# A change to a kernel

A Trainium2 kernel in raw Bass. Each change is traced through the code before it is run; then its result is given, and at the end why.

## The inputs

From the reference program:

~~~python
D_MODEL = 1024
BATCH = 1
SEQ = 512
DEPTH = 2
CHUNK = 64
HEAD_DIM = 64
ROPE_THETA = 10000.0
RMS_EPS = 1e-6
A_Q_HEADS = 8
A_KV_HEADS = 2
A_WINDOW = 128
A_WINDOW_CHUNKS = A_WINDOW // CHUNK
B_HEADS = 4
B_LEFT_CHUNKS = 8
REL_CLIP = 128
C_HEADS = 4
C_BLOCK = 128
D_FF = 2816
CONV_WIDTH = 3
A_Q = A_Q_HEADS * HEAD_DIM
A_KV = A_KV_HEADS * HEAD_DIM
B_HD = B_HEADS * HEAD_DIM
C_HD = C_HEADS * HEAD_DIM
IN_SPLITS = [A_Q, A_KV, A_KV, B_HD, B_HD, B_HD, C_HD, C_HD, C_HD, C_HEADS]
N_IN = sum(IN_SPLITS)
N_BRANCH = 3
kernel_name = "hybrid_gated_swa_chunkrel_fox_convglu"
_drawn_inputs = setup_inputs
def setup_inputs(seed: int = 0) -> dict:
    key = jax.random.key(seed)
    ks = jax.random.split(key, 20)
    f32 = jnp.float32
    def nrm(k, shape, scale):
        return jax.random.normal(k, shape, f32) * scale
    L = DEPTH
    return {
        "x": nrm(ks[0], (BATCH, SEQ, D_MODEL), 1.0),
        "norm1_g": 1.0 + nrm(ks[1], (L, D_MODEL), 0.02),
        "w_in": nrm(ks[2], (L, D_MODEL, N_IN), D_MODEL ** -0.5),
        "b_f": 3.0 + nrm(ks[3], (L, C_HEADS), 0.5),
        "sinks": nrm(ks[4], (L, A_Q_HEADS), 0.5),
        "rel_bias": nrm(ks[5], (L, B_HEADS, 2 * REL_CLIP + 1), 0.1),
        "w_gate": nrm(ks[6], (L, D_MODEL, N_BRANCH * D_MODEL), D_MODEL ** -0.5),
        "b_gate": nrm(ks[7], (L, N_BRANCH * D_MODEL), 0.02),
        "w_br_a": nrm(ks[8], (L, A_Q, D_MODEL), A_Q ** -0.5),
        "w_br_b": nrm(ks[9], (L, B_HD, D_MODEL), B_HD ** -0.5),
        "w_br_c": nrm(ks[10], (L, C_HD, D_MODEL), C_HD ** -0.5),
        "w_out": nrm(ks[11], (L, D_MODEL, D_MODEL), D_MODEL ** -0.5),
        "norm2_g": 1.0 + nrm(ks[12], (L, D_MODEL), 0.02),
        "w_up": nrm(ks[13], (L, D_MODEL, 2 * D_FF), D_MODEL ** -0.5),
        "conv_w": nrm(ks[14], (L, CONV_WIDTH, 2 * D_FF), CONV_WIDTH ** -0.5),
        "conv_b": nrm(ks[15], (L, 2 * D_FF), 0.02),
        "w_down": nrm(ks[16], (L, D_FF, D_MODEL), D_FF ** -0.5),
        "final_g": 1.0 + nrm(ks[17], (D_MODEL,), 0.02),
    }
def setup_inputs(seed=0):
    import zlib
    import numpy as np
    out = dict(_drawn_inputs(seed))
    spreads = {}
    factors = {'norm1_g': 5.404,
     'sinks': 8.0,
     'rel_bias': 6.722,
     'b_gate': 8.0,
     'norm2_g': 2.786,
     'final_g': 2.873}
    for name, (base, spread) in spreads.items():
        noise = np.random.default_rng([zlib.crc32(name.encode()), seed]).standard_normal(out[name].shape)
        drawn = base * np.exp(spread * noise) if base else spread * noise
        out[name] = __import__('jax').numpy.asarray(drawn.astype(out[name].dtype))
    for name, factor in factors.items():
        out[name] = (out[name] * factor).astype(out[name].dtype)
    return out
~~~

## The kernel

This version passes the check below. Parts that the changes do not touch are left out, as marked.

~~~python
from contextlib import ExitStack
import concourse.bass as bass
import numpy as np
from concourse import mybir
F32 = mybir.dt.float32
F32R = mybir.dt.float32r
ACT = mybir.ActivationFunctionType
ALU = mybir.AluOpType
P = 128
L = 2
S = 512
D = 1024
C = D // P
T = S // P
HD = 64
Q_SCALE = HD ** -0.5
# ... lines 17 to 19 left out
REL_CLIP = 128
D_FF = 2816
FF = D_FF // P
HALVES = (12, 10)
NEG = -1e30
LOWEST = -3e38
RAW = 4
SPL = 2
SLOT = 8 * P
# ... lines 29 to 32 left out
MIX = WIN + GATES + WOUT
NMIX = len(MIX)
# ... lines 35 to 39 left out
Q_WIN = {0: 0, 1: 1, 2: 2, 3: 3, 6: 4, 7: 5, 12: 6, 13: 7}
K_WIN = {4: 0, 8: 1, 9: 2, 14: 3, 15: 4}
# ... lines 42 to 47 left out
STEPS = [(p, t, s) for p in range(PAIRS) for t in range(T) for s in range(2)]
# ... lines 49 to 86 left out
AHEAD, INSIDE, GMIX = groups_of_mixer()
NBANK = 4
# ... lines 89 to 110 left out
CONST_AT, CONST_COLS = {}, 0
# ... lines 112 to 120 left out
def width(step):
    p, t, _ = STEPS[step]
# ... lines 123 to 137 left out
    def __init__(self, sem, per_layer, head=0):
        self.sem, self.per_layer, self.head = sem, per_layer, head
    def at(self, layer, n):
        return layer * self.per_layer + (n + 1 + self.head)
def build(nc, A):
    with ExitStack() as ctx:
# ... lines 144 to 147 left out
        def sem(name):
            return ctx.enter_context(nc.semaphore(name))
# ... lines 150 to 160 left out
        rt = sb("rt", [P, S])
# ... lines 162 to 166 left out
        consts = sb("consts", [P, CONST_COLS])
# ... lines 168 to 174 left out
        gains = sb("gains", [P, (2 * L + 1) * C])
        conv = sb("conv", [P, L * 2 * FF * 4])
        small = sb("small", [P, 3 * C + 9])
# ... lines 178 to 181 left out
        stat = sb("stat", [P, 2, T])
# ... lines 183 to 188 left out
        rel_ext = nc.dram_tensor("rel_ext", [L * 4, 640], F32, kind="Internal").ap()
        rel_rows = nc.dram_tensor("rel_rows", [L, 4, P, S], F32, kind="Internal").ap()
        x_in = q[:, :, :].rearrange("p c s -> p (c s)").rearrange("p (t d) -> p t d", t=T)
        out_st = x_in
        ext = k[0:8, 0:2, :].rearrange("p c s -> p (c s)")
        relr = k[0:8, 2, 0:2 * REL_CLIP + 1]
# ... lines 195 to 201 left out
        HP = S + 2
        pads = q[:, :, :].rearrange("p c s -> p (c s)")[:, 0:4 * HP].rearrange("p (i s) -> p i s", i=4)
        hpad = [[pads[:, 2 * i + j, :] for j in range(2)] for i in range(2)]
        cv = [[k[:, 2 * i + j, :] for j in range(2)] for i in range(2)]
        th = [v[:, j].rearrange("p t d -> p (t d)") for j in range(2)]
        bank = [ps(f"dense{i}") for i in range(NBANK)]
        bank_s = [ps("scores0"), ps("scores1")]
        bank_t = ps("turned")
# ... lines 210 to 216 stand in the diff
        tab_in = sem("tab_in")
        small_in = sem("small_in")
        wf_in = sem("wf_in")
        relrow_in = sem("relrow_in")
        x_turned = sem("x_turned")
        w_hi = signal("w_hi", UNITS)
        w_lo = signal("w_lo", UNITS, RAW)
# ... lines 224 to 226 left out
        h_new = signal("h_new", 2 * C, C)
        hg_hi = signal("hg_hi", 2 * C, C)
        hg_lo = signal("hg_lo", 2 * C, C)
        sq_done = signal("sq_done", 2 * C, C)
        ssum_done = signal("ssum_done", 2 * C, C)
        ms = signal("ms", 2)
        rms = signal("rms", 2)
        rrms = signal("rrms", 2)
        diag_done = signal("diag_done", 2)
        rt_ps = signal("rt_ps", 2)
        rt_done = signal("rt_done", 2)
# ... lines 238 to 275 left out
        pad0 = signal("pad0", 1)
        tap2 = signal("tap2", 2 * FF)
        tap1 = signal("tap1", 2 * FF)
        tap0 = signal("tap0", 2 * FF)
        tanh = signal("tanh", FF)
        silu = signal("silu", FF)
        glu = signal("glu", FF)
        glu_hi = signal("glu_hi", FF)
# ... lines 284 to 290 stand in the diff
        def wait_alone(eng, name, sem_, value):
            eng.wait_ge(sem_, value)
            eng.sem_inc(past_wait[name], 1)
        def gain(row, m):
            return gains[:, dsl(row * C + m, 1)]
        def cpar(l, chunk, what):
            return conv[:, dsl(l * (2 * FF * 4) + chunk * 4 + what, 1)]
# ... lines 298 to 304 left out
        for n_, u_ in enumerate(MIX):
            for kind_, c_, g_ in AHEAD[n_]:
                freed[g_] = ({"v": v_done, "aug": aug, "rel": rel_m}[kind_], c_)
            for i_, g_ in enumerate(INSIDE[n_]):
                if u_[0] == "win":
                    freed[g_] = (rope_cos, u_[1]) if u_[1] in ROPE else (qkv, u_[1])
                elif u_[0] == "gate":
                    freed[g_] = (gate_x, u_[1] * C + u_[2])
                elif u_[0] == "proj":
                    e_ = u_[1] * C + 2 * u_[2] + i_
                    freed[g_] = (summed, e_) if u_[1] == 0 else (prod, e_ - C)
                else:
                    freed[g_] = (h_new, u_[1])
        block = ctx.enter_context(nc.Block())
        UP0 = (0, 2 * HALVES[0] + 2 * C)
        DOWN0 = (2 * HALVES[0], 2 * FF + 2 * C)
        PAIR0 = (0, HALVES[0])
        def down_order(half):
            u = 0
            for m4 in range(0, C, 4):
                for part in range(2):
                    for m in range(m4, m4 + 4):
                        yield u, m, part
# ... lines 328 to 338 stand in the diff
            w_br = [A["w_br_a"].rearrange("l (a c p) n -> l a p c n", a=2, p=HD),
                    A["w_br_b"].rearrange("l (c p) n -> l p c n", p=P),
                    A["w_br_c"].rearrange("l (c p) n -> l p c n", p=P)]
            w_up = A["w_up"].rearrange("l (c p) n -> l p c n", p=P)
            w_down = A["w_down"].rearrange("l (c p) n -> l p c n", p=P)
# ... lines 344 to 347 left out
            def load_mixer(l, n):
                u, s = MIX[n], raw_slot(n)
                wait_alone(sp, "sp", w_lo.sem, w_lo.at(l, n - RAW))
                here = dsl(l, 1)
                if u[0] == "win" and u[1] < A_PAIRS:
                    dst = slot(s, 0, P, P, SLOT)
                    for a in range(2):
                        col = (u[1] + A_PAIRS * a) * HD
                        sp.dma_start(dst[:, :, a * HD:(a + 1) * HD],
                                     one(w_in[here, :, :, col:col + HD])).then_inc(raw_in[s], 16)
                elif u[0] == "win":
                    sp.dma_start(slot(s, 0, P, P, SLOT),
# ... lines 360 to 375 left out
            def load_up(l, f, s, col):
                back = RAW if not isinstance(f, int) or f >= 2 else 2
                wait_alone(sp, "sp", w_lo.sem, w_lo.at(l, NMIX + f - back))
                sp.dma_start(slot(s, 0, P, P, SLOT),
                             one(w_up[dsl(l, 1), :, :, dsl(col, P)])).then_inc(raw_in[s], 16)
            def load_up_pair(l, half, j, jj):
                f = UP0[half] + 2 * j
                for i in range(2):
                    load_up(l, f + i, (2 * jj + i) % RAW, (i * FF + PAIR0[half] + j) * P)
            def load_down(l, half):
                part_k = HALVES[half] // 2
                for u, m, part in down_order(half):
                    f = DOWN0[half] + u
                    s = f % RAW
                    wait_alone(sp, "sp", w_lo.sem, w_lo.at(l, NMIX + f - RAW))
                    c0 = PAIR0[half] + part * part_k
                    sp.dma_start(slot(s, 0, P, P, part_k * P),
                                 one(w_down[dsl(l, 1), :, c0:c0 + part_k, m * P:(m + 1) * P])).then_inc(raw_in[s], 16)
            def load_layer_head(l):
                wait_alone(sp, "sp", scores.sem, scores.at(l, -1))
                sp.dma_start(tab[:, :, :], A["rotary"]).then_inc(tab_in, 16)
# ... lines 397 to 416 stand in the diff
                    with sp.Fori(1, HALVES[half] // 2) as it:
                        for jj in range(2):
# ... lines 419 to 425 stand in the diff
            sp.wait_ge(stored, 2 * T * 16)
        @block.tensor
        def _(pe):
            mm = nc.tensor.matmul
            pe.sem_inc(used.sem, used.head)
            pe.sem_inc(turned.sem, turned.head)
# ... lines 432 to 440 stand in the diff
                    last = nc.tensor.transpose(bank[c % 4][:, t * P:(t + 1) * P], x_in[:, t, c * P:(c + 1) * P],
                                               ident[:, :])
                last.then_inc(x_turned, 1)
            pe.wait_ge(h_new.sem, C)
            def split_mm(out, col, s, xhi, xlo, start, stop, m=P):
# ... lines 446 to 449 left out
            def bank_free(l, g):
                if g < NBANK:
                    pe.wait_ge(h_new.sem, h_new.at(l, g - NBANK))
# ... lines 453 to 455 left out
            def mean_squares(l, e, done):
                pe.wait_ge(ssum_done.sem, done)
                for t in range(T):
                    last = mm(bank_t[:, t:t + 1], ssum[:, t * P:(t + 1) * P], mean_col[:, :], start=True, stop=True)
                last.then_inc(ms.sem, 1)
            def spread_rt(l, e):
                pe.wait_ge(diag_done.sem, diag_done.at(l, e))
                mm(bank_t[:, :], ones[:, :], diag[:, :], start=True, stop=True).then_inc(rt_ps.sem, 1)
            def step_scores(l, i):
# ... lines 465 to 483 left out
                last = mm(b[:, 0:w], q[r, qc, t * P:(t + 1) * P], k[r, kc, k0:k0 + w], start=True, stop=not forget)
                if forget:
                    f = 32 * (2 * (p - A_PAIRS - B_PAIRS) + s)
                    last = mm(b[:, 0:w], tab[f:f + 2, 0, t * P:(t + 1) * P], tab[f:f + 2, 1, 0:w],
                              start=False, stop=True)
                last.then_inc(scores.sem, 1)
            def step_turn(l, i):
# ... lines 491 to 494 left out
                for j in range(width(i) // P):
                    last = nc.tensor.transpose(bank_t[:, j * P:(j + 1) * P], prob[i % 3][:, j * P:(j + 1) * P],
                                               ident[:, :])
                last.then_inc(turned.sem, 1)
            def step_pv(l, i):
# ... lines 500 to 507 left out
                for j in range(nk):
                    last = mm(bank_y[s * HD:(s + 1) * HD, t * P:(t + 1) * P],
# ... lines 510 to 519 left out
            def turn_v(l, c, out):
                pe.wait_ge(qkv.sem, qkv.at(l, [i for i in V_WIN if V_WIN[i] == c][0]))
                for t in range(T):
                    last = nc.tensor.transpose(out[:, t * P:(t + 1) * P], vt[:, t * P:(t + 1) * P], ident[:, :])
                return last
            def ahead(l, n):
                if n == F_AT:
                    pe.wait_ge(wf_lo_s.sem, wf_lo_s.at(l, 0))
                    pe.wait_ge(rt_done.sem, rt_done.at(l, 0))
                    for c in range(C):
                        mm(bank_t[0:4, :], wf_hi[:, c, :], hg[:, 0, c, :], start=c == 0, stop=False)
                        mm(bank_t[0:4, :], wf_hi[:, c, :], hg[:, 1, c, :], start=False, stop=False)
                        last = mm(bank_t[0:4, :], wf_lo[:, c, :], hg[:, 0, c, :], start=False, stop=c == C - 1)
# ... lines 533 to 536 left out
                for kind, c, g in AHEAD[n]:
                    bank_free(l, g)
                    if kind == "v":
                        last = turn_v(l, c, bank[g % 4])
# ... lines 541 to 557 left out
            def mixer_unit(l, n):
# ... lines 559 to 562 left out
                done = 0
                for i, (gi, col, xhi, xlo, start, stop) in enumerate(tiles):
# ... lines 565 to 572 left out
                    last = split_mm(bank[INSIDE[n][gi] % 4][:, :], col, s, xhi, xlo, start, stop)
# ... lines 574 to 581 left out
            def up_unit(l, s, bank_wait, b, first=False, mid=None):
                sig, e = bank_wait
                pe.wait_ge(sig.sem, sig.at(l, e))
                for c in range(C):
                    if first:
                        pe.wait_ge(hg_lo.sem, hg_lo.at(l, c))
                    last = split_mm(bank[b][:, :], c * P, s, hg[:, 0, c, :], hg[:, 1, c, :], c == 0, c == C - 1)
                    if mid is not None and c == 4:
                        mid()
                last.then_inc(used.sem, 1)
            def up_pair(l, half, j, jj, first):
                f = UP0[half] + 2 * j
                for i in range(2):
                    pe.wait_ge(w_lo.sem, w_lo.at(l, NMIX + f + i))
                    lead = first and half == 0
                    if not isinstance(j, int) or j >= 2:
                        before = (hp, 2 * (PAIR0[half] + j) + i - NBANK)
                    else:
                        before = (h_mid if half else h_new, C - NBANK + 2 * j + i)
                    up_unit(l, i, before, 2 * jj + i, first=lead and i == 0,
                            mid=(lambda: spread_rt(l, 1)) if lead and i == 1 else None)
                    if lead and i == 0:
                        mean_squares(l, 1, ssum_done.at(l, C - 1))
            def down(l, half):
                nk = HALVES[half] // 2
                for u, m, part in down_order(half):
                    f = DOWN0[half] + u
                    pe.wait_ge(w_lo.sem, w_lo.at(l, NMIX + f))
                    if part == 0 and m < NBANK:
                        pe.wait_ge(hp.sem, hp.at(l, 2 * (PAIR0[half] + HALVES[half]) - NBANK + m))
                    elif part == 0:
                        done = (h_mid.sem, h_mid.at(l, m - NBANK)) if half == 0 else (h_new.sem, h_new.at(l, C + m - NBANK))
                        pe.wait_ge(*done)
                    for c in range(nk):
                        ch = part * nk + c
                        if m == 0:
                            pe.wait_ge(glu_lo.sem, glu_lo.at(l, PAIR0[half] + ch))
                        last = split_mm(bank[m % 4][:, :], c * P, f % SPL, act2[:, ch, 0, :], act2[:, ch, 1, :],
                                        part == 0 and c == 0, part == 1 and c == nk - 1)
                    last.then_inc(used.sem, 1)
            with pe.Fori(0, L) as l:
                for n in range(NMIX):
                    ahead(l, n)
                    mixer_unit(l, n)
                    if n == 0:
                        mean_squares(l, 0, ssum_done.at(l, -1))
                for half in range(2):
                    for j in range(2):
                        up_pair(l, half, j, j, j == 0)
                    with pe.Fori(1, HALVES[half] // 2) as it:
                        for jj in range(2):
# ... lines 633 to 645 stand in the diff
                last.then_inc(t_fin, 1)
        @block.scalar
        def _(act):
            fn = nc.scalar.activation
            act.sem_inc(p_t.sem, p_t.head)
            act.sem_inc(gate_t.sem, gate_t.head)
            def split_hi(l, n, s, r, arrived, cols):
                act.wait_ge(raw_in[r], arrived)
                act.wait_ge(used.sem, used.at(l, n - SPL))
                fn(whi[:, s, 0:cols], raw[:, r, 0:cols], ACT.Copy).then_inc(w_hi.sem, 1)
            def split_hi_mixer(l, n):
                split_hi(l, n, n % SPL, raw_slot(n), raw_value(l, n), unit_cols(MIX[n]))
            def split_hi_ffn(l, f, r, cols):
                split_hi(l, NMIX + f, r % SPL, r, raw_value_ffn(l, f, r), cols)
            def norm_chunk(m, row, ready, free_sq):
                act.wait_ge(h_new.sem, ready)
                fn(hg[:, 0, m, :], h[:, m, :], ACT.Copy, scale=gain(row, m)).then_inc(hg_hi.sem, 1)
                if free_sq is not None:
                    act.wait_ge(ssum_done.sem, free_sq)
                fn(sq[m % 2][:, :], h[:, m, :], ACT.Square).then_inc(sq_done.sem, 1)
            def root(l, e):
                act.wait_ge(ms.sem, ms.at(l, e))
                fn(stat[:, 0, :], bank_t[:, 0:T], ACT.Sqrt, bias=eps).then_inc(rms.sem, 1)
# ... lines 669 to 674 stand in the diff
            def forget_logs(l):
                act.wait_ge(small_in, 16 * l + 16)
                act.wait_ge(f_x.sem, f_x.at(l, 0))
                fn(f_aux[0:4, :], f_lin[0:4, :], ACT.Abs, bias=small[0:4, 3 * C + 8:3 * C + 9]).then_inc(f_abs.sem, 1)
                act.wait_ge(f_abs.sem, f_abs.at(l, 0))
                fn(f_aux[0:4, :], f_aux[0:4, :], ACT.Exp, scale=-1.0).then_inc(f_exp.sem, 1)
                act.wait_ge(f_exp.sem, f_exp.at(l, 0))
                fn(f_aux[0:4, :], f_aux[0:4, :], ACT.Ln, bias=1.0).then_inc(f_log.sem, 1)
            def step_exp(l, i):
                p, _, s = STEPS[i]
                w, r = width(i), i % 4
                act.wait_ge(s_neg.sem, s_neg.at(l, i))
                if p < A_PAIRS:
                    head = p + A_PAIRS * s
                    fn(sink_e[:, r:r + 1], small[:, 3 * C + head:3 * C + head + 1], ACT.Exp, bias=nmx[:, r:r + 1])
                fn(prob[i % 3][:, 0:w], prob[i % 3][:, 0:w], ACT.Exp, bias=nmx[:, r:r + 1],
                   accum_out=sums[:, r:r + 1]).then_inc(s_exp.sem, 1)
            def step_copy(l, i):
# ... lines 693 to 695 left out
                fn(probT[i % 2][:, 0:w], bank_t[:, 0:w], ACT.Copy).then_inc(p_t.sem, 1)
            def branch_hi(l, p):
                act.wait_ge(pv.sem, pv.at(l, 8 * p + 7))
                fn(act2[:, p, 0, :], bank_y[:, :], ACT.Copy).then_inc(y_hi.sem, 1)
# ... lines 700 to 706 left out
            def rotate(l, n):
# ... lines 708 to 711 left out
                scale = Q_SCALE if n in Q_WIN else 1.0
                for r in range(4):
                    src, sign = (r + 1, -scale) if r % 2 == 0 else (r - 1, scale)
                    last = fn(rot[32 * r:32 * r + 32, :], bank[g % 4][32 * src:32 * src + 32, :], ACT.Copy, scale=sign)
                last.then_inc(rotated.sem, 1)
            def merged_hi(l, m):
                act.wait_ge(summed.sem, summed.at(l, 2 * C + m))
                fn(act2[:, MERGED_AT[m], 0, :], acc[m], ACT.Copy, scale=0.5).then_inc(m_hi.sem, 1)
            def after(l, n):
                u = MIX[n]
                if u[0] == "win" and u[1] in ROPE:
                    rotate(l, n)
                if u[0] == "gate":
                    e = u[1] * C + u[2]
                    if e == 0:
                        act.wait_ge(half_b.sem, half_b.at(l, 0))
                    act.wait_ge(gate_x.sem, gate_x.at(l, e))
                    t = tmp[u[2] % 2]
                    fn(t[:, :], t[:, :], ACT.Tanh, scale=0.5, bias=gate_b[:, e:e + 1]).then_inc(gate_t.sem, 1)
                if u[0] == "proj" and u[1] == 2:
                    for m in (2 * u[2], 2 * u[2] + 1):
                        merged_hi(l, m)
# ... lines 734 to 771 stand in the diff
                        split_hi_ffn(l, 0, 0, SLOT)
                    if n == 0:
                        act.wait_ge(wf_in, 16 * l + 16)
                        fn(wf_hi[:, :, :], wf[:, :, :], ACT.Copy).then_inc(wf_hi_s.sem, 1)
# ... lines 776 to 814 stand in the diff
            dve.sem_inc(w_lo.sem, w_lo.head)
            dve.sem_inc(s_max.sem, s_max.head)
            dve.sem_inc(s_neg.sem, s_neg.head)
            dve.sem_inc(y_lo.sem, y_lo.head)
            dve.sem_inc(wf_lo_s.sem, wf_lo_s.head)
            dve.sem_inc(glu_lo.sem, glu_lo.head)
            dve.wait_ge(rel_in, 16)
            ve.tensor_copy(ext[:, 0:383], relr[:, 0:1].to_broadcast([8, 383]))
            ve.memset(ext[:, 639:640], 0.0)
            ve.tensor_copy(ext[:, 383:639], relr[:, 0:2 * REL_CLIP]).then_inc(ext_ready, 1)
            dve.wait_ge(const_in, 48)
            for c in range(C):
                dve.wait_ge(x_turned, c + 1)
                ve.tensor_copy(h[:, c, :], bank[c % 4][:, :]).then_inc(h_new.sem, 1)
                if c > 0:
                    dve.wait_ge(hg_hi.sem, c)
                    ve.scalar_tensor_tensor(out=hg[:, 1, c - 1, :], in0=h[:, c - 1, :], scalar=gain(0, c - 1),
                                            in1=hi_f[:, c - 1, :], op0=ALU.mult, op1=ALU.subtract).then_inc(hg_lo.sem, 1)
            dve.wait_ge(hg_hi.sem, C)
            ve.scalar_tensor_tensor(out=hg[:, 1, C - 1, :], in0=h[:, C - 1, :], scalar=gain(0, C - 1),
                                    in1=hi_f[:, C - 1, :], op0=ALU.mult, op1=ALU.subtract).then_inc(hg_lo.sem, 1)
# ... lines 836 to 841 left out
            def split_lo_ffn(l, f, r, cols):
                split_lo(l, NMIX + f, r % SPL, r, cols)
            def norm_lo(l, e, m, row):
                dve.wait_ge(hg_hi.sem, hg_hi.at(l, e))
                ve.scalar_tensor_tensor(out=hg[:, 1, m, :], in0=h[:, m, :], scalar=gain(row, m), in1=hi_f[:, m, :],
                                        op0=ALU.mult, op1=ALU.subtract).then_inc(hg_lo.sem, 1)
            def reciprocal_rms(l, e):
                dve.wait_ge(rms.sem, rms.at(l, e))
                ve.reciprocal(stat[:, 1, :], stat[:, 0, :]).then_inc(rrms.sem, 1)
                dve.wait_ge(rrms.sem, rrms.at(l, e))
                for t in range(T):
                    last = ve.tensor_scalar(diag[:, t * P:(t + 1) * P], ident[:, :], stat[:, 1, t:t + 1], None, ALU.mult)
                last.then_inc(diag_done.sem, 1)
            def scale_tables(l):
                dve.wait_ge(rt_done.sem, rt_done.at(l, 0))
                dve.wait_ge(tab_in, 16 * l + 16)
                for i in range(2):
                    ve.tensor_tensor(tab[:, i, :], tab[:, i, :], rt[:, :], ALU.mult).then_inc(tab_r.sem, 1)
# ... lines 860 to 897 left out
            def step_norm(l, i):
                p, _, _ = STEPS[i]
# ... lines 900 to 937 left out
            def after(l, n):
# ... lines 939 to 944 left out
                if u[0] == "win":
                    i = u[1]
                    if i in ROPE:
                        scale = Q_SCALE if i in Q_WIN else 1.0
                        dst = q[:, Q_WIN[i], :] if i in Q_WIN else k[:, K_WIN[i], :]
# ... lines 950 to 956 left out
                    elif i in Q_WIN:
                        ve.scalar_tensor_tensor(out=q[:, Q_WIN[i], :], in0=b[:, :], scalar=Q_SCALE, in1=rt[:, :],
                                                op0=ALU.mult, op1=ALU.mult).then_inc(qkv.sem, 1)
                    elif i in K_WIN:
                        ve.tensor_tensor(k[:, K_WIN[i], :], b[:, :], rt[:, :], ALU.mult).then_inc(qkv.sem, 1)
                    else:
                        dve.wait_ge(v_turn.sem, v_turn.at(l, V_WIN[i] - 1))
                        ve.tensor_tensor(vt[:, :], b[:, :], rt[:, :], ALU.mult).then_inc(qkv.sem, 1)
                elif u[0] == "gate":
                    ve.tensor_tensor(tmp[u[2] % 2][:, :], b[:, :], rt[:, :], ALU.mult).then_inc(gate_x.sem, 1)
                elif u[0] == "proj":
                    for i in range(2):
# ... lines 969 to 977 left out
                        if u[1] == 0:
                            ve.scalar_tensor_tensor(out=acc[m], in0=t[:, :], scalar=1.0, in1=bi[:, :],
                                                    op0=ALU.add, op1=ALU.mult).then_inc(summed.sem, 1)
                        else:
                            ve.scalar_tensor_tensor(out=t[:, :], in0=t[:, :], scalar=1.0, in1=bi[:, :],
                                                    op0=ALU.add, op1=ALU.mult).then_inc(prod.sem, 1)
                            dve.wait_ge(prod.sem, prod.at(l, e - C))
                            ve.tensor_tensor(acc[m], acc[m], t[:, :], ALU.add).then_inc(summed.sem, 1)
                    if u[1] == 2:
                        for m in (2 * u[2], 2 * u[2] + 1):
                            dve.wait_ge(m_hi.sem, m_hi.at(l, m))
                            ve.scalar_tensor_tensor(out=act2[:, MERGED_AT[m], 1, :], in0=acc[m], scalar=0.5,
                                                    in1=act2[:, MERGED_AT[m], 0, :].bitcast(F32),
                                                    op0=ALU.mult, op1=ALU.subtract).then_inc(m_lo.sem, 1)
                else:
                    m = u[1]
                    ve.tensor_tensor(h[:, m, :], h[:, m, :], b[:, :], ALU.add).then_inc(h_new.sem, 1)
                    if m == C - 1:
                        norm_lo(l, m, m, 2 * l + 1)
            def hp_evac(l, half, i, j, jj):
                dve.wait_ge(used.sem, used.at(l, NMIX + UP0[half] + 2 * j + i))
                ve.tensor_tensor(hpad[i][jj][:, 2:HP], bank[2 * jj + i][:, :], rt[:, :], ALU.mult).then_inc(hp.sem, 1)
            def taps(l, half, i, j, jj):
                pair = PAIR0[half] + j
                e = 2 * pair + i
                dve.wait_ge(tap2.sem, tap2.at(l, e))
                ve.scalar_tensor_tensor(out=cv[i][jj], in0=hpad[i][jj][:, 1:HP - 1], scalar=cpar(l, i * FF + pair, 1),
                                        in1=cv[i][jj], op0=ALU.mult, op1=ALU.add).then_inc(tap1.sem, 1)
# ... lines 1006 to 1012 stand in the diff
                ve.scalar_tensor_tensor(out=th[jj], in0=th[jj], scalar=1.0, in1=cv[0][jj],
                                        op0=ALU.add, op1=ALU.mult).then_inc(silu.sem, 1)
                dve.wait_ge(silu.sem, silu.at(l, pair))
# ... lines 1016 to 1021 stand in the diff
            def down_evac(l, half, u, m):
                if half == 1 and m > 0:
                    norm_lo(l, C + m - 1, m - 1, 2 * l + 2)
# ... lines 1025 to 1045 stand in the diff
            with dve.Fori(0, L) as l:
                split_lo_mixer(l, 0)
                for n in range(NMIX):
                    if n + 1 < NMIX:
                        split_lo_mixer(l, n + 1)
                    else:
                        split_lo_ffn(l, 0, 0, SLOT)
                    if n == 0:
# ... lines 1054 to 1056 left out
                        reciprocal_rms(l, 0)
                        continue
                    if n == 1:
                        scale_tables(l)
                        after(l, 0)
                    if n == F_AT + 1:
                        forget_sum(l)
                    if n == 9:
                        halve_gate_bias(l)
                    for i in range(N_STEPS[n]):
                        attention_step(l, STEP0[n] + i)
                    after(l, n)
                    if n + 1 < NMIX:
# ... lines 1070 to 1110 stand in the diff
                if e % C == 0:
                    wait_alone(pool, "pool", sq_done.sem, ready)
                    nc.gpsimd.tensor_copy(ssum[:, :], sq[0][:, :]).then_inc(ssum_done.sem, 1)
                else:
# ... lines 1115 to 1120 stand in the diff
                for e in range(2 * C):
                    add_square(e, sq_done.at(l, e), ssum_done.at(l, e - 1))
def kernel(**inputs):
    import concourse.bacc as bacc
    from concourse.bass_utils import run_bass_kernel_spmd
    a = {name: np.ascontiguousarray(x) for name, x in inputs.items()}
# ... lines 1127 to 1129 left out
    norms = np.stack([a["norm1_g"], a["norm2_g"]], 1).reshape(2 * L, D)
    small = np.zeros((L, P, 3 * C + 9), np.float32)
    small[:, :, 0:3 * C] = np.moveaxis(chunks(a["b_gate"]), 0, 1)
    small[:, :, 3 * C:3 * C + 8] = a["sinks"][:, None, :]
    small[:, 0:4, 3 * C + 8] = a["b_f"]
    conv = np.concatenate([a["conv_w"], a["conv_b"][:, None, :]], 1)
    conv = np.moveaxis(chunks(conv), 2, 3).reshape(P, -1)
    arrays = {
        "x": a["x"], "w_in": a["w_in"], "w_gate": a["w_gate"], "w_br_a": a["w_br_a"], "w_br_b": a["w_br_b"],
        "w_br_c": a["w_br_c"], "w_out": a["w_out"], "w_up": a["w_up"], "w_down": a["w_down"],
        "gains": chunks(np.concatenate([norms, a["final_g"][None]], 0)).reshape(P, -1),
        "conv": conv, "small": small,
        "rel_rev": a["rel_bias"][:, :, ::-1].reshape(L * 4, 2 * REL_CLIP + 1),
# ... lines 1143 to 1153 left out
~~~

## The check

Each version is built for the chip and then run in the instruction-level simulator with its race detector on. The run must end, and the outputs must be finite and agree with the reference within bounds. A version can fail by a data race, a semaphore race, a deadlock, NaN or inf, wrong values, a read of memory that it has not written, or a refusal by the build. The simulator fills memory that was never written with NaN and refuses most reads of bytes that still belong to an earlier tile.

## Change 1, to the kernel above

~~~diff
--- before.py
+++ after.py
@@ -210,7 +210,7 @@
         bank_y = ps("branch")
         raw_in = [sem(f"raw_in{i}") for i in range(RAW)]
         const_in = sem("const_in")
-        x_in_s = sem("x_in_s")
+        x_in_s = [sem(f"x_in{i}") for i in range(4)]
         rel_in = sem("rel_in")
         rel_out = sem("rel_out")
         ext_ready = sem("ext_ready")
@@ -284,7 +284,8 @@
         glu_lo = signal("glu_lo", FF, 2)
         y_fin = sem("y_fin")
         t_fin = sem("t_fin")
-        o_fin = sem("o_fin")
+        o_fin_v = sem("o_fin_v")
+        o_fin_a = sem("o_fin_a")
         stored = sem("stored")
         dsl = bass.ds
         past_wait = {e: sem(f"past_wait_{e}") for e in ("sp", "dve", "pool")}
@@ -328,11 +329,10 @@
                         u += 1
         @block.sync
         def _(sp):
-            for t in range(T):
-                sp.dma_start(x_in[:, t, :], A["x"][0, t * P:(t + 1) * P, :]).then_inc(x_in_s, 16)
-            sp.dma_start(relr, A["rel_rev"]).then_inc(rel_in, 16)
-            for dst, name in ((consts[:, :], "consts"), (gains[:, :], "gains"), (conv[:, :], "conv")):
-                sp.dma_start(dst, A[name]).then_inc(const_in, 16)
+            x_tiles = A["x"][0].rearrange("(t p) d -> p t d", p=P)
+            for i in range(4):
+                sp.dma_start(x_in[:, :, i * 2 * P:(i + 1) * 2 * P],
+                             x_tiles[:, :, i * 2 * P:(i + 1) * 2 * P]).then_inc(x_in_s[i], 16)
             w_in = A["w_in"].rearrange("l (c p) n -> l p c n", p=P)
             w_gate = A["w_gate"].rearrange("l (c p) n -> l p c n", p=P)
             w_out = A["w_out"].rearrange("l (c p) n -> l p c n", p=P)
@@ -397,20 +397,18 @@
                 wait_alone(sp, "sp", wf_lo_s.sem, wf_lo_s.at(l, -1))
                 sp.dma_start(wf[:, :, :], one(w_in[dsl(l, 1), :, :, 18 * P:18 * P + 4])).then_inc(wf_in, 16)
                 wait_alone(sp, "sp", gate_t.sem, gate_t.at(l, -1))
+                sp.dma_start(small[:, :], A["small"][dsl(l, 1), :, :].rearrange("l p n -> p (l n)")).then_inc(small_in, 16)
+            def load_rel(l):
                 wait_alone(sp, "sp", s_neg.sem, s_neg.at(l, -1))
-                sp.dma_start(small[:, :], A["small"][dsl(l, 1), :, :].rearrange("l p n -> p (l n)")).then_inc(small_in, 16)
+                sp.wait_ge(rel_out, 16 * (1 + L * 4))
                 sp.dma_start(rel[:, :, :], rel_rows[dsl(l, 1), :, :, :].rearrange("l h p s -> p (l h) s")).then_inc(relrow_in, 16)
-            sp.wait_ge(ext_ready, 1)
-            sp.dma_start(rel_ext[:, :], ext[:, 0:640]).then_inc(rel_out, 16)
-            sp.wait_ge(rel_out, 16)
-            for i in range(L * 4):
-                shifted = bass.AP(tensor=rel_ext.tensor, offset=i * 640, ap=[[1, P], [1, S]])
-                sp.dma_start(rel_rows[i // 4, i % 4], shifted).then_inc(rel_out, 16)
-            sp.wait_ge(rel_out, 16 * (1 + L * 4))
             with sp.Fori(0, L) as l:
-                load_layer_head(l)
                 for n in range(NMIX):
                     load_mixer(l, n)
+                    if n == 0:
+                        load_layer_head(l)
+                    if n == 3:
+                        load_rel(l)
                 for half in range(2):
                     for j in range(2):
                         load_up_pair(l, half, j, j)
@@ -419,7 +417,7 @@
                             load_up_pair(l, half, it * 2 + jj, jj)
                     load_down(l, half)
             for i in range(2 * T):
-                sp.wait_ge(o_fin, i + 1)
+                sp.wait_ge(o_fin_a if i % 2 else o_fin_v, i // 2 + 1)
                 t, half = i // 2, i % 2
                 sp.dma_start(A["out"][0, t * P:(t + 1) * P, half * S:(half + 1) * S],
                              out_st[:, t, half * S:(half + 1) * S]).then_inc(stored, 16)
@@ -432,9 +430,10 @@
             pe.sem_inc(pv.sem, pv.head)
             pe.sem_inc(scores.sem, scores.head)
             pe.sem_inc(v_turn.sem, v_turn.head)
-            pe.wait_ge(x_in_s, 16 * T)
             pe.wait_ge(const_in, 48)
             for c in range(C):
+                if c % 2 == 0:
+                    pe.wait_ge(x_in_s[c // 2], 16)
                 if c >= 4:
                     pe.wait_ge(h_new.sem, c - 3)
                 for t in range(T):
@@ -633,13 +632,12 @@
                             up_pair(l, half, it * 2 + jj, jj, False)
                     down(l, half)
             mean_squares(L, 0, ssum_done.at(L, -1))
-            spread_rt(L, 0)
             for i in range(2 * T):
                 t, half = i // 2, i % 2
                 if t == 0:
                     pe.wait_ge(y_fin, 4 * half + 4)
                 if i >= 4:
-                    pe.wait_ge(o_fin, i - 3)
+                    pe.wait_ge(o_fin_a if i % 2 else o_fin_v, i // 2 - 1)
                 for c in range(4):
                     last = nc.tensor.transpose(bank[i % 4][:, c * P:(c + 1) * P],
                                                h[:, 4 * half + c, t * P:(t + 1) * P], ident[:, :])
@@ -669,6 +667,9 @@
             def rt_copy(l, e):
                 act.wait_ge(rt_ps.sem, rt_ps.at(l, e))
                 fn(rt[:, :], bank_t[:, :], ACT.Copy).then_inc(rt_done.sem, 1)
+            for dst, name in ((consts[:, :], "consts"), (gains[:, :], "gains"), (conv[:, :], "conv")):
+                act.dma_start(dst, A[name]).then_inc(const_in, 16)
+            act.dma_start(relr, A["rel_rev"]).then_inc(rel_in, 16)
             act.wait_ge(const_in, 48)
             for c in range(C):
                 norm_chunk(c, 0, c + 1, c - 1 if c >= 2 else None)
@@ -734,38 +735,30 @@
                 if u[0] == "wout":
                     m = u[1]
                     norm_chunk(m, 2 * l + 1, h_new.at(l, m), ssum_done.at(l, m - 2))
-            def conv_tap2(l, i, jj, j, pair):
+            def conv_tap2(l, i, jj, pair):
                 act.wait_ge(hp.sem, hp.at(l, 2 * pair + i))
                 act.wait_ge(glu_lo.sem, glu_lo.at(l, pair - 2))
                 fn(cv[i][jj], hpad[i][jj][:, 2:HP], ACT.Identity, scale=cpar(l, i * FF + pair, 2),
                    bias=cpar(l, i * FF + pair, 3)).then_inc(tap2.sem, 1)
-            def tail_act(l, half, j, jj):
+            def up_pair(l, half, j, jj, before):
+                f, pair = UP0[half] + 2 * j, PAIR0[half] + j
+                if not (half == 0 and isinstance(j, int) and j == 0):
+                    split_hi_ffn(l, f, 2 * jj, SLOT)
+                if before:
+                    conv_tap2(l, 0, 1 - jj, pair - 1)
+                split_hi_ffn(l, f + 1, 2 * jj + 1, SLOT)
+                if before:
+                    gated(l, half, j - 1, 1 - jj)
+            def gated(l, half, j, jj):
                 pair = PAIR0[half] + j
-                conv_tap2(l, 1, jj, j, pair)
+                conv_tap2(l, 1, jj, pair)
                 act.wait_ge(tap0.sem, tap0.at(l, 2 * pair))
                 fn(th[jj], cv[0][jj], ACT.Tanh, scale=0.5).then_inc(tanh.sem, 1)
-            def glu_hi_act(l, half, j, jj):
-                pair = PAIR0[half] + j
                 act.wait_ge(glu.sem, glu.at(l, pair))
                 fn(act2[:, dsl(j, 1), 0, :].rearrange("p c s -> p (c s)"), th[jj], ACT.Copy).then_inc(glu_hi.sem, 1)
-            def up_pair(l, half, j, jj, prev):
-                f = UP0[half] + 2 * j
-                split_hi_ffn(l, f, (2 * jj) % RAW, SLOT)
-                prev(0)
-                split_hi_ffn(l, f + 1, (2 * jj + 1) % RAW, SLOT)
-                prev(1)
-                conv_tap2(l, 0, jj, j, PAIR0[half] + j)
-            def prev_pair(l, half, j, jj):
-                def run(part):
-                    if part == 0:
-                        tail_act(l, half, j, jj)
-                    else:
-                        glu_hi_act(l, half, j, jj)
-                return run
             with act.Fori(0, L) as l:
+                split_hi_mixer(l, 0)
                 for n in range(NMIX):
-                    if n == 0:
-                        split_hi_mixer(l, 0)
                     if n + 1 < NMIX:
                         split_hi_mixer(l, n + 1)
                     else:
@@ -776,39 +769,42 @@
                         root(l, 0)
                     if n == 1:
                         rt_copy(l, 0)
+                    if n > 0:
+                        after(l, n - 1)
                     if n == F_AT:
                         forget_logs(l)
                     for i in range(N_STEPS[n]):
                         attention_step(l, STEP0[n] + i)
-                    after(l, n)
+                after(l, NMIX - 1)
                 for half in range(2):
                     last = HALVES[half] - 1
+                    up_pair(l, half, 0, 0, False)
                     if half == 0:
-                        split_hi_ffn(l, 1, 1, SLOT)
                         root(l, 1)
                         rt_copy(l, 1)
-                        conv_tap2(l, 0, 0, 0, 0)
-                    else:
-                        up_pair(l, half, 0, 0, lambda part: None)
-                    up_pair(l, half, 1, 1, prev_pair(l, half, 0, 0))
+                    up_pair(l, half, 1, 1, True)
                     with act.Fori(1, HALVES[half] // 2) as it:
                         for jj in range(2):
-                            up_pair(l, half, it * 2 + jj, jj, prev_pair(l, half, it * 2 + jj - 1, 1 - jj))
-                    prev = prev_pair(l, half, last, 1)
+                            up_pair(l, half, it * 2 + jj, jj, True)
                     cols = HALVES[half] // 2 * P
+                    done = None
                     for u, m, part in down_order(half):
                         f = DOWN0[half] + u
                         split_hi_ffn(l, f, f % RAW, cols)
-                        if u < 2:
-                            prev(u)
-                        if half == 1:
-                            done = [x for x in down_order(half) if x[0] == u - 1 and x[2] == 1]
-                            for _, md, _ in done:
-                                norm_chunk(md, 2 * l + 2, h_new.at(l, C + md), ssum_done.at(l, C + md - 2))
+                        if u == 0:
+                            conv_tap2(l, 0, 1, PAIR0[half] + last)
+                        if u == 1:
+                            gated(l, half, last, 1)
+                        if half == 1 and done is not None:
+                            norm_chunk(done, 2 * l + 2, h_new.at(l, C + done), ssum_done.at(l, C + done - 2))
+                        done = m if part == 1 else None
                     if half == 1:
                         norm_chunk(C - 1, 2 * l + 2, h_new.at(l, 2 * C - 1), ssum_done.at(l, 2 * C - 3))
             root(L, 0)
-            rt_copy(L, 0)
+            act.wait_ge(rrms.sem, rrms.at(L, 0))
+            for i in range(1, 2 * T, 2):
+                act.wait_ge(t_fin, i + 1)
+                fn(out_st[:, i // 2, S:2 * S], bank[i % 4][:, :], ACT.Copy, scale=stat[:, 1, i // 2:i // 2 + 1]).then_inc(o_fin_a, 1)
         @block.vector
         def _(dve):
             ve = nc.vector
@@ -1006,7 +1002,7 @@
                 dve.wait_ge(tap1.sem, tap1.at(l, e))
                 ve.scalar_tensor_tensor(out=cv[i][jj], in0=hpad[i][jj][:, 0:S], scalar=cpar(l, i * FF + pair, 0),
                                         in1=cv[i][jj], op0=ALU.mult, op1=ALU.add).then_inc(tap0.sem, 1)
-            def tail(l, half, j, jj):
+            def gated(l, half, j, jj):
                 pair = PAIR0[half] + j
                 taps(l, half, 1, j, jj)
                 dve.wait_ge(tanh.sem, tanh.at(l, pair))
@@ -1016,6 +1012,8 @@
                 dve.wait_ge(tap0.sem, tap0.at(l, 2 * pair + 1))
                 ve.scalar_tensor_tensor(out=th[jj], in0=th[jj], scalar=0.5, in1=cv[1][jj],
                                         op0=ALU.mult, op1=ALU.mult).then_inc(glu.sem, 1)
+            def gated_lo(l, half, j, jj):
+                pair = PAIR0[half] + j
                 dve.wait_ge(glu_hi.sem, glu_hi.at(l, pair))
                 to = act2[:, dsl(j, 1), :, :].rearrange("p c i s -> p (c i) s")
                 ve.tensor_tensor(to[:, 1, :], th[jj], to[:, 0, :].bitcast(F32), ALU.subtract).then_inc(glu_lo.sem, 1)
@@ -1025,21 +1023,26 @@
                 dve.wait_ge(used.sem, used.at(l, NMIX + DOWN0[half] + u))
                 ve.tensor_tensor(h[:, m, :], h[:, m, :], bank[m % NBANK][:, :],
                                  ALU.add).then_inc(h_new.sem if half else h_mid.sem, 1)
-            def up_pair(l, half, j, jj, prev):
+            def up_pair(l, half, j, jj, before, before2):
                 f = UP0[half] + 2 * j
-                split_lo_ffn(l, f, 2 * jj, SLOT)
-                prev(0)
+                if not (half == 0 and isinstance(j, int) and j == 0):
+                    split_lo_ffn(l, f, 2 * jj, SLOT)
+                if before2:
+                    gated_lo(l, half, j - 2, jj)
+                if before:
+                    taps(l, half, 0, j - 1, 1 - jj)
+                    hp_evac(l, half, 1, j - 1, 1 - jj)
+                elif half == 1:
+                    down_evac(l, 0, 2 * C - 1, C - 1)
                 split_lo_ffn(l, f + 1, 2 * jj + 1, SLOT)
-                prev(1)
+                if before:
+                    gated(l, half, j - 1, 1 - jj)
+                elif half == 0:
+                    reciprocal_rms(l, 1)
+                    ve.memset(pads[:, :, 0:2], 0.0).then_inc(pad0.sem, 1)
+                    dve.wait_ge(pad0.sem, pad0.at(l, 0))
+                    dve.wait_ge(rt_done.sem, rt_done.at(l, 1))
                 hp_evac(l, half, 0, j, jj)
-                taps(l, half, 0, j, jj)
-            def prev_pair(l, half, j, jj):
-                def run(part):
-                    if part == 0:
-                        hp_evac(l, half, 1, j, jj)
-                    else:
-                        tail(l, half, j, jj)
-                return run
             def halve_gate_bias(l):
                 dve.wait_ge(small_in, 16 * l + 16)
                 ve.tensor_scalar(gate_b[:, :], small[:, 0:3 * C], 0.5, None, ALU.mult).then_inc(half_b.sem, 1)
@@ -1070,41 +1073,38 @@
                         ahead(l, n + 1)
                 for half in range(2):
                     last = HALVES[half] - 1
-                    if half == 0:
-                        split_lo_ffn(l, 1, 1, SLOT)
-                        reciprocal_rms(l, 1)
-                        ve.memset(pads[:, :, 0:2], 0.0).then_inc(pad0.sem, 1)
-                        dve.wait_ge(pad0.sem, pad0.at(l, 0))
-                        dve.wait_ge(rt_done.sem, rt_done.at(l, 1))
-                        hp_evac(l, 0, 0, 0, 0)
-                        taps(l, 0, 0, 0, 0)
-                    else:
-                        up_pair(l, half, 0, 0, lambda part: down_evac(l, 0, 2 * C - 1, C - 1) if part == 0 else None)
-                    up_pair(l, half, 1, 1, prev_pair(l, half, 0, 0))
+                    up_pair(l, half, 0, 0, False, False)
+                    up_pair(l, half, 1, 1, True, False)
                     with dve.Fori(1, HALVES[half] // 2) as it:
                         for jj in range(2):
-                            up_pair(l, half, it * 2 + jj, jj, prev_pair(l, half, it * 2 + jj - 1, 1 - jj))
-                    prev = prev_pair(l, half, last, 1)
+                            up_pair(l, half, it * 2 + jj, jj, True, True)
                     done = None
                     for u, m, part in down_order(half):
                         f = DOWN0[half] + u
                         split_lo_ffn(l, f, f % RAW, HALVES[half] // 2 * P)
-                        if u < 2:
-                            prev(u)
+                        if u == 0:
+                            gated_lo(l, half, last - 1, 0)
+                            taps(l, half, 0, last, 1)
+                            hp_evac(l, half, 1, last, 1)
+                        if u == 1:
+                            gated(l, half, last, 1)
+                        if u == 2:
+                            gated_lo(l, half, last, 1)
                         if done is not None:
                             down_evac(l, half, u - 1, done)
                         done = m if part == 1 else None
                     if half == 1:
                         down_evac(l, half, 2 * C - 1, C - 1)
                         norm_lo(l, 2 * C - 1, C - 1, 2 * l + 2)
-            reciprocal_rms(L, 0)
-            dve.wait_ge(rt_done.sem, rt_done.at(L, 0))
             for c in range(C):
-                ve.scalar_tensor_tensor(out=h[:, c, :], in0=h[:, c, :], scalar=gain(2 * L, c), in1=rt[:, :],
-                                        op0=ALU.mult, op1=ALU.mult).then_inc(y_fin, 1)
-            for i in range(2 * T):
+                ve.tensor_scalar(h[:, c, :], h[:, c, :], gain(2 * L, c), None, ALU.mult).then_inc(y_fin, 1)
+            dve.wait_ge(rms.sem, rms.at(L, 0))
+            ve.reciprocal(stat[:, 1, :], stat[:, 0, :]).then_inc(rrms.sem, 1)
+            dve.wait_ge(rrms.sem, rrms.at(L, 0))
+            for i in range(0, 2 * T, 2):
                 dve.wait_ge(t_fin, i + 1)
-                ve.tensor_copy(out_st[:, i // 2, (i % 2) * S:(i % 2 + 1) * S], bank[i % 4][:, :]).then_inc(o_fin, 1)
+                ve.tensor_scalar(out_st[:, i // 2, 0:S], bank[i % 4][:, :], stat[:, 1, i // 2:i // 2 + 1], None,
+                                 ALU.mult).then_inc(o_fin_v, 1)
         @block.gpsimd
         def _(pool):
             def add_square(e, ready, own):
@@ -1115,6 +1115,12 @@
                     pool.wait_ge(sq_done.sem, ready)
                     pool.wait_ge(ssum_done.sem, own)
                     nc.gpsimd.tensor_tensor(ssum[:, :], ssum[:, :], sq[e % 2][:, :], ALU.add).then_inc(ssum_done.sem, 1)
+            pool.wait_ge(ext_ready, 1)
+            pool.dma_start(rel_ext[:, :], ext[:, 0:640]).then_inc(rel_out, 16)
+            pool.wait_ge(rel_out, 16)
+            for i in range(L * 4):
+                shifted = bass.AP(tensor=rel_ext.tensor, offset=i * 640, ap=[[1, P], [1, S]])
+                pool.dma_start(rel_rows[i // 4, i % 4], shifted).then_inc(rel_out, 16)
             for c in range(C):
                 add_square(c, c + 1, c)
             with pool.Fori(0, L) as l:
~~~

### Trace

1. Hunks in order.
- `x_in_s` becomes four semaphores; `o_fin` becomes `o_fin_v` and `o_fin_a`.
- SP loads x in four column blocks of 256; the constant and `relr` loads move to ACT.
- `load_layer_head` moves after `load_mixer(l, 0)`. The `rel` load moves after unit 3 with the `rel_out` wait. The rel_ext/rel_rows DMAs move to Pool.
- PE: x waits per block, no final `spread_rt`, and the two o_fin semaphores for bank reuse.
- ACT: FFN pipeline regrouped, `after` delayed by one unit, and a final scaled copy of odd output halves.
- DVE: `gated_lo` split off, `up_pair` regrouped. The final gain is applied to `h` with no rt; even output halves are scaled by `stat[:, 1, t]`.
- Pool: the rel DMAs come before the squares.

2. x load. Block i holds columns 256i to 256i+255. PE chunk c reads columns 128c to 128c+127 and waits on `x_in_s[c // 2]` at 16: c=0 block 0, c=3 block 1, c=7 block 3. Each semaphore serves one DMA, so 16 means that block has landed. `const_in` 48 counts all three loads, wherever issued. Closed.

3. rel tables. `ext` and `relr` alias `k`. DVE waits `rel_in` 16, builds ext, and signals `ext_ready`; Pool waits 1, stores, waits `rel_out` 16, then issues eight copies. SP waits 16*(1+8)=144, which only all nine DMAs reach. Could DVE overwrite `k` while the store still reads ext? The first `k` result uses `rt`, which descends from `ms`, from `ssum_done`, from Pool's squares, and those follow `pool.wait_ge(rel_out, 16)`. The store is complete by then. Closed.

4. `small` reload. Its wait on `s_neg` is gone and `gate_t.at(l, -1)` remains. The sink exps are ACT work for the 32 steps with p < 4, and the last gate Tanh is also ACT work. Their relative place depends on `STEP0`, which is left out. No fault can be shown here.

5. ACT `after(l, n-1)` now follows `split_hi_mixer(l, n+1)`. Is there a cycle? In iteration n DVE does `split_lo(n+1)` before `after(n)`, where it may need ACT's rotation of n. ACT reaches that after `split_hi(n+2)`, which needs `used(n)` and raw n+2, whose load needs `w_lo(n-2)`. None of these waits on DVE's `after(n)`. At n=1 ACT runs `rt_copy`, then `after(0)`; DVE runs `scale_tables`, then `after(0)`. No cycle. The waits at the top of `rotate` are left out, so the bank reuse there rests on unseen lines.

6. FFN, pair 0 of half 0. Unit 0 was split in the mixer loop, so both engines skip it and split unit 1; DVE then does the reciprocal, the pads, the `rt_done` wait and `hp_evac(0)`. PE runs unit 0, mean squares, and unit 1 with `spread_rt` inside. The counts agree.
Middle trip j=4, jj=0: ACT splits f, runs tap2(0, pair 3), splits f+1, then `gated(3)`. DVE splits f, runs `gated_lo(2)`, taps(0, 3), hp(1, 3), the second split, `gated(3)`, hp(0, 4). Tap2 order is 6, 7, 8, matching e = 2*pair+i; hp order is 6, 7, 8.
ACT tap2 of pair 3 waits `glu_lo` of pair 1, produced in DVE trip 3. So cv and th have no early overwrite: `th[0]` of pair 2 is consumed by `gated_lo(2)`, and the pair 4 Tanh comes behind `glu_lo` 2. `hpad[0][0]` is rewritten for pair 4 after DVE waited on tap2 of pair 2.
Last trips: u=0 runs `gated_lo(last-1)` and taps(0, last), u=1 `gated(last)`, u=2 `gated_lo(last)`. PE's first down unit at m=0 waits each glu_lo. Does u=2 need PE to have finished u=0? ACT split u=2 waits `used(u=0)`. In `down_order`, u=0..3 are m=0..3 with part 0, half the channels each. For half 0, u=0 reads channels 0..5, whose glu_lo came long before; u=1..3 likewise have part 0, and part 1 begins at u=4. No cycle.

7. Output banks. PE i=4 waits `o_fin_v >= 1` (i=0 copied), i=5 waits `o_fin_a >= 1` (i=1), i=7 waits 2 (i=3). SP i=7 waits `o_fin_a` 4. Banks 0 and 2 are DVE's, 1 and 3 ACT's. `stat[:, 1]` is read after `rrms` by both. After the transpose, tokens are on partitions, so scaling by `stat[:, 1, t]` is right arithmetic, and the gain is per partition before it. The ACT operands are a legal PSUM source, SBUF destination and [P,1] scale. Closed.

8. The removed final block. Before, DVE ran `reciprocal_rms(L, 0)` and waited on `rt_done` before touching `h`. That chain (rms, ms, the last `ssum_done`, the last `sq_done`) put every ACT `Square` of `h` before DVE's rewrite. Now the loop `ve.tensor_scalar(h[:, c, :], h[:, c, :], gain(2 * L, c), ...)` comes first and `dve.wait_ge(rms.sem, ...)` comes after it. What still orders the squares?
On the last layer ACT ends with `norm_chunk(C - 1, 4, ...)`: `fn(hg[:, 0, 7, :], h[:, 7, :], ACT.Copy, ...)` increments `hg_hi`; then comes a wait on `ssum_done`, then `fn(sq[1][:, :], h[:, 7, :], ACT.Square)` increments `sq_done`.
DVE's last wait before the gain loop is in `norm_lo(l, 2 * C - 1, C - 1, 4)`: `hg_hi.at(l, 15)`. That is satisfied by the Copy, the instruction before the Square.

9. Chunks 0 to 6: their Squares precede the chunk 7 Copy on ACT's queue, which the Trainium skill calls strict FIFO, and DVE has seen that Copy complete. Those are covered.
Chunk 7: the Square reads `h[:, 7, :]` after its own wait on Pool's `ssum_done` of chunk 5. DVE writes `h[:, 7, :]` as the eighth gain operation, having waited on nothing later than the Copy. Could another signal reach DVE? `y_fin` is DVE's own; `sq_done` is consumed only by Pool; `ms` and `rms` reach DVE after the loop. The `Fori` loops are per engine and DVE's tail has no other wait ahead of the gain writes. So the ACT read and the DVE write of the same 512 columns are unordered.

10. In time, seven gain operations and a norm_lo run between the Copy and the write, so the Square probably reads the old data and values may come out right. That is luck of timing, stretched further if Pool lags on chunk 5; no semaphore makes it so. A race detector that follows waits reports it on every schedule.

11. Forecast: the only shown fault is the write-after-read on `h[:, 7, :]` between ACT's last Square and DVE's early gain multiply. Steps 4 and 5 leave only unseen lines. Wrong values would need the race to be lost, which is less likely than its being reported. A data race is forecast.

Verdict before the run: it fails with a data race (chance of passing: 13 in 100).

### Result

The version failed with a data race.

~~~text
RaceCondition: Single-core race (core 0)
WRITE(h) without proper synchronization with prior op READ(h) which is Activation instruction #992, but this WRITE is only synchronized with Activation instructions through #991.
Prior Instruction I-7358 : ACT Activation wait:S[ssum_done]>=R[Activation_tmp_7318] out=[dt.float32@probT1_set:[[512, 128], [1, 512]]] in=[dt.float32@h_set+3584:[[4096, 128], [1, 512]], 0, 1, 0] func=ActivationFunctionType.Square  update:S[sq_done]++1
Current Instruction I-10047 : DVE TensorScalarPtr out=[dt.float32@h_set+3584:[[4096, 128], [1, 512]]] in=[dt.float32@h_set+3584:[[4096, 128], [1, 512]], dt.float32@gains_set+39:[[40, 128], [1, 1]]] op0=AluOpType.mult reverse0=False op1=AluOpType.bypass reverse1=False apply_transpose=False is_tensor_scalar_addr=False is_scalar_tensor_tensor=False is_tensor_tensor_scan=False negate_second_output=False  update:S[y_fin]++1
~~~

## Trying a fix

Steps 8 and 9 found it: the message's READ, `Activation instruction #992`, is the Square at `h_set+3584`, chunk 7; #991 is the Copy behind `hg_hi`. The I-10047 gain write can wait for that Square's own `sq_done`; waiting there keeps the other seven gains ahead of `rms`.

~~~diff
--- before.py
+++ after.py
@@ -1098,4 +1098,6 @@
                         norm_lo(l, 2 * C - 1, C - 1, 2 * l + 2)
             for c in range(C):
+                if c == C - 1:
+                    dve.wait_ge(sq_done.sem, sq_done.at(L, -1))
                 ve.tensor_scalar(h[:, c, :], h[:, c, :], gain(2 * L, c), None, ALU.mult).then_inc(y_fin, 1)
             dve.wait_ge(rms.sem, rms.at(L, 0))
~~~

`sq_done.at(L, -1)` is 2 * 16 + 8 = 40, exactly the 8 opening Squares plus 16 in each of two layers, so the wait counts the last Square and no later increment exists. That Square needs only Pool's chunk 5 sum, so no cycle arises. Chunks 0 to 6 stay covered by the Copy. The remaining risk is a later race in the output tail that this report hid; its bank and `out_st` counts recount correctly. Chance of passing: 89 in 100.

The patched version passed the check.

The run confirms that the wait for 40 removes the reported race, and it shows no second fault in the simulator; the patched version was not run on a chip. It cures the fault with no excess order: only chunk 7's gain is held, and its overlap with the last Square is given up. "That Square needs only Pool's chunk 5 sum" is too narrow: `norm_chunk` first waits on `h_new`, which DVE raises before the gain loop, so still no cycle arises.

## Why change 1 failed

The deciding rule is in the Trainium skill's overview: engines run independently and are ordered only by semaphores. Before the change, `reciprocal_rms(L, 0)` and the `rt_done` wait stood in front of the gain loop, and their chain ran through Pool's sums. A chip could therefore square scaled data and spoil the final norm, if the Square, held by its Pool wait, came late (not run).

The trace in hindsight. The forecast was right, and by the real cause. Steps 8 and 9 decided it, and both hold.

Step 4 (the reload of `small`) and the bank reuse in step 5 rested on left-out lines. The patched version keeps both, so its pass settles them for the simulator only. Step 10's timing, that the Square "probably reads the old data", is for a chip a guess that the report does not test. The trace named no second fault, and the run of the patched version showed none.

To carry over. When a rewrite lets an engine write a buffer before a wait it used to follow, list every other engine's reads of the old data and check that a remaining wait covers the last one on each engine. A signal raised by the reader's preceding instruction does not cover it.
